# A change to a kernel

A Trainium2 kernel in raw Bass. Each change is traced through the code before it is run; then its result is given, and at the end why.

## The inputs

From the reference program:

~~~python
D_MODEL = 1024
BATCH = 1
SEQ = 512
DEPTH = 2
CHUNK = 64
N_B_LAYERS = DEPTH // 2
N_A_LAYERS = DEPTH - N_B_LAYERS
SSM_EXPAND = 2
SSM_D_INNER = SSM_EXPAND * D_MODEL
SSM_HEAD_DIM = 64
SSM_HEADS = SSM_D_INNER // SSM_HEAD_DIM
SSM_GROUPS = 8
SSM_HEADS_PER_GROUP = SSM_HEADS // SSM_GROUPS
SSM_STATE = 128
SSM_CONV = 4
SSM_CONV_DIM = SSM_D_INNER + 2 * SSM_GROUPS * SSM_STATE
SSM_IN_DIM = 2 * SSM_D_INNER + 2 * SSM_GROUPS * SSM_STATE + SSM_HEADS
SSD_CHUNK = CHUNK
DT_MIN = 0.001
DT_MAX = 0.1
DIFF_HEAD_DIM = 64
DIFF_V_DIM = 2 * DIFF_HEAD_DIM
DIFF_HEADS = D_MODEL // DIFF_V_DIM
DIFF_WIDTH = DIFF_HEADS * DIFF_V_DIM
KV_DIM = DIFF_HEADS * 2 * DIFF_HEAD_DIM + DIFF_WIDTH
Q_BLOCK = 128
ALIBI_MAX_EXP = 8.0
EPS = 1e-5
DEPTH_2 = 1
N_META = 16
D_MIX = D_MODEL
D_POOL = D_MIX // 4
POOL_WINDOWS = (2, 4, 8, 16)
POOL_GROUPS = len(POOL_WINDOWS)
POOL_GW = D_POOL // POOL_GROUPS
D_CONV = D_MIX // 4
CONV_K = 31
D_RNN = D_MIX - D_POOL - D_CONV
RG_HEADS = 8
def setup_inputs(seed=0):
    out = dict(first_inputs(seed))
    for name, value in second_inputs(seed + 1).items():
        if name != "x":
            out[name + "_2"] = value
    return out
def setup_inputs(seed=0):
    import zlib
    import numpy as np
    out = dict(_drawn_inputs(seed))
    spreads = {}
    factors = {'a_conv_b': 4.003,
     'kv_norm_g': 2.69,
     'b_norm_g': 2.713,
     'b_sub_g': 3.797,
     'convb_dw_b_2': 5.932,
     'convb_ln_g_2': 3.73,
     'convb_ln_b_2': 8.0,
     'rg_b_a_2': 62.382,
     'rg_b_x_2': 36.152}
    for name, (base, spread) in spreads.items():
        noise = np.random.default_rng([zlib.crc32(name.encode()), seed]).standard_normal(out[name].shape)
        drawn = base * np.exp(spread * noise) if base else spread * noise
        out[name] = __import__('jax').numpy.asarray(drawn.astype(out[name].dtype))
    for name, factor in factors.items():
        out[name] = (out[name] * factor).astype(out[name].dtype)
    return out
~~~

## The kernel

This version passes the check below. Parts that the changes do not touch are left out, as marked.

~~~python
import math
from contextlib import ExitStack
import concourse.bass as bass
from concourse import mybir
ALU = mybir.AluOpType
ACT = mybir.ActivationFunctionType
AX = mybir.AxisListType
F32 = mybir.dt.float32
F32R = mybir.dt.float32r
P = 128
D = 1024
KT = D // P
# ... lines 13 to 17 left out
GROUPS = 8
# ... lines 19 to 33 left out
U_MLP = U_OUT2 + 8
UP_PLAIN = 4
U_DOWN = U_MLP + UP_PLAIN
U_LAST = U_DOWN + 16
U_END = U_LAST + 16
PAIRS = (6, 8)
PAIR0 = (0, 6)
USED = GROUPS
# ... lines 42 to 79 left out
class Lin:
    def __init__(self, c, k=0, reg=None):
        self.c, self.k, self.reg = c, k, reg
    def __add__(self, n):
        return Lin(self.c + n, self.k, self.reg)
    def __sub__(self, n):
        return self + (-n)
    def __mul__(self, n):
        return Lin(self.c * n, self.k * n, self.reg)
    @property
    def half(self):
        assert self.k % 2 == 0
        return Lin(self.c // 2, self.k // 2, self.reg)
    @property
    def par(self):
        assert self.k % 2 == 0
        return self.c % 2
    @property
    def v(self):
        return self.c if self.reg is None or self.k == 0 else self.reg * self.k + self.c
# ... lines 100 to 122 left out
def build(nc, t):
    with ExitStack() as ctx:
# ... lines 125 to 127 left out
        w_hi = sb("w_hi", [P, 2, KT, P], F32R)
        w_lo = sb("w_lo", [P, 2, KT, P], F32R)
# ... lines 130 to 188 left out
        x_tok = place(NT, D, at=0)
# ... lines 190 to 246 left out
        def slots(a, q, w):
            a = a[:, :].rearrange("p (h k m) -> p h k m", h=2, k=4)
            return {"A": a, "Q": blocks_of(q[:, :]),
                    "PR": w[:, 1, :, :].rearrange("p (k a) m -> p k a m", a=2),
                    "U": w[:, 0, 0:4, :], "D": w[:, 0, 4:8, :]}
        s_hi = slots(over("pair_hi", 12032, 1024), over("q_hi", 0, 512, base=mixw_at), w_hi)
        s_lo = slots(over("pair_lo", 13056, 1024), over("q_lo", 512, 512, base=mixw_at), w_lo)
        top[0] = 6 * T2 + 2 * SEQ
        osb = place(NT, D)
        gout = place(D)
        scratch = place(NT, SEQ)
        S = {}
        for name in (
            "anorm_in par_in con_in tab_in x_in0 x_in1 x_in2 x_in3 meta_in lam_in dist_in bd_in pw_in raw0 raw1 ab_in acs_out gout_in out0 out1 "
            "hi_ready lo_ready unit_done acc_read part_done "
            "act_own dve_own pool_own seg_ready relu_done "
            "consts_set warm_set x_tp x_hi x_lo x_cpv x_cpa dtw_ready xsum_ready xsd_ready rs_ready rb_ready rt_ready "
            "dt_done dt_pre dt_x dt_row dt_exp dt_tok dt_acs dt_tp tok_ready gt_ready tap_ready "
            "pre_silu silu_done mexp_ready dec_ready e_ready tpx_ready cb_ready bt_ready xw_ready m_ready "
            "st_ready s_ready y_ready u_ready gsq_ready gadd_ready gst_ready gsr_ready gsd_ready grs_ready grb_ready un_ready uh_ready "
            "ul_ready "
            "sq_ready ss_ready nst_ready ah_ready al_ready nsd_ready nrs_ready nrb_ready nrt_ready bh_ready bl_ready "
            "sc_ready scs_ready mx_ready ex_ready w_ready wt_tp wt_ready v_half sg_ready o_ready osd_ready "
            "on_ready ont_ready og_ready oh_ready ol_ready "
            "meta_sq s2_ready r1_ready rr_ready "
            "bg_ready tap0_ready dw_ready ln_tp ln_sd ln_shift ln_ready lnb_tp cs_ready pwm_ready xc0_ready "
            "sp_done tanh_done ln_stat xc_ready rg_ready rga_ready at_ready m2_ready mu_ready scan_ready ge_ready yc_ready "
            "pool_ready poolm_ready yf_ready yh_ready yl_ready half_hi half_lo "
            "lam_sum lam_exp sp_pre sp_exp "
            "ft_ready fh_ready fl_ready left_add left_sq left_ready right_add right_done osum_ready ors_ready left_done left_end out_done").split():
            S[name] = ctx.enter_context(nc.semaphore(name))
        for name, before in (("w_raw0", "x_in0"), ("w_raw1", "x_in1"), ("w_sum", "xw_ready"), ("w_hi", "mexp_ready"),
                             ("w_lo", "bt_ready"), ("w_pe", "tpx_ready"), ("w_kept", "dec_ready"), ("w_relu", "gsd_ready"),
                             ("w_added", "s_ready"), ("t_sum", "u_ready"), ("t_hi", "gsr_ready"), ("half_read", "st_ready"),
                             ("res_ready", "un_ready")):
            S[name] = S[before]
        block = ctx.enter_context(nc.Block())
        def bank(i):
            return psum[:, i, :]
        def acc(m):
            return psum[:, m.par, :]
        def acc2(m):
            return psum[:, 2 * m.par:2 * m.par + 2, 0:HALF2]
        def wide_block(w, u):
            return w[:, u.par, :, :].rearrange("p (k a) m -> p k (a m)", k=2)
        def first_values(m):
            return m.reg is None and m.c == M_ATT + 1
        def value_bank(m, half):
            return bank(2) if half and first_values(m) else acc(m + half)
        def value_block(w, u):
            return w[:, u.par, :, :].rearrange("p (k a) m -> p k (a m)", k=4)
        def halves(v):
            return v.rearrange("p (a b) -> p a b", a=2)
        def stat_at(c, n=NT, rows=P):
            return stat[0:rows, c:c + n]
        pe_count, raw_count = {}, {}
        for half in range(2):
            for i in range(PAIRS[half]):
                q = PAIR0[half] + i
                raw_count[q] = 1 + sum(raw_count.get((j, i % 2), 0) for j in range(q))
                raw_count[q, i % 2] = 1
                if i:
                    for name, p in (("M1", q), ("M4", q - 1), ("M6", q), ("M2", q), ("M5", q), ("M7", q), ("M3", q)):
                        pe_count[name, p] = len(pe_count) + 1
                else:
# ... lines 312 to 318 stand in the diff
            return S[f"w_raw{(q - PAIR0[q >= PAIR0[1]]) % 2}"], 16 + 16 * raw_count[q]
# ... lines 320 to 328 stand in the diff
            return S["w_relu"], USED + 2 * q + 1 + ("C11", "C21").index(name)
        def on_added(name, q):
            return S["w_added"], USED + 2 * q + 1 + ("C22", "C12").index(name)
        def raw_of(q):
            return pair_raw[(q - PAIR0[q >= PAIR0[1]]) % 2].rearrange("p (h k) a m -> p h k a m", h=2)
        X_SUM, X_SD, X_RS = 0, 4, 8
        G_SD, G_RS, DEC = 12, 16, 20
        G_SUM = X_SUM
        A_MX, A_NB, A_SUM, A_RC = 28, 36, 44, 52
        O_SUM, O_SD, O_RS = 60, 64, 68
        O_LEFT, O_BIAS = G_SD, G_RS
        LAM, SLOPE, EA, LAMS = 72, 73, 74, 94
        N_SD, N_RS, N_R2 = 76, 82, 88
        O_INV = 94
        @block.sync
        def _(sp):
            def load(u, w, k0, col):
                if u.reg is not None or u.c >= 2:
                    sp.wait_ge(S["lo_ready"], (u - 1).v)
                src = w.rearrange("(k p) m -> p k m", p=P)[:, k0:k0 + KT, ds(col.v, P)]
                sp.dma_start(w_raw[:, u.par, :, :], src).then_inc(S[f"raw{u.par}"], 16)
            def group(g, j0=0):
                for j, c in list(enumerate(ssd_cols(g)))[j0:]:
                    load(g * 6 + (U_MAMBA + j), t["a_w_in"], 0, c)
            sp.dma_start(ident, t["consts"][:, K_ID:K_ID + P]).then_inc(S["con_in"], 16)
            for i in range(4):
                if i == 1:
                    load(Lin(U_MAMBA), t["a_w_in"], 0, ssd_cols(Lin(0))[0])
                if i == 3:
                    sp.dma_start(wdt, t["w_dt"]).then_inc(S["raw0"], 16)
                sp.dma_start(x_tok[:, :, 256 * i:256 * i + 256], t["x"].rearrange("(t p) d -> p t d", p=P)
                             [:, :, 256 * i:256 * i + 256]).then_inc(S[f"x_in{i}"], 16)
            group(Lin(0), 1)
            group(Lin(1))
            with sp.Fori(0, 3) as i:
                group(Lin(2, 2, i))
                group(Lin(3, 2, i))
            for k in range(2):
                for m in range(4):
                    load(Lin(U_WOUT + 4 * k + m), t["a_w_out"], k * KT, Lin(m * P))
            with sp.Fori(0, 2) as i:
                for k in range(2):
                    for m in range(2):
                        load(Lin(U_WOUT + 8 + 2 * k + m, 4, i), t["a_w_out"], k * KT, Lin(4 + m, 2, i) * P)
            def head(n):
                u = n * 4 + U_ATT
                k, q, v = head_slots(n)
                load(u + k, t["w_kv"], 0, n * P)
                for j in (q, *v) if q < v[0] else (*v, q):
                    if j == q:
                        load(u + q, t["b_w_in"], 0, n * P)
                    elif odd_head(n):
                        load(u + j, t["b_w_in"], 0, (n + (j - 3)) * P + D)
                    else:
                        load_values(u + j, j - v[0], n * P + D)
            def load_values(u, part, col):
                sp.wait_ge(S["lo_ready"], (u - 1).v)
                src = t["w_kv"].rearrange("(k p) m -> p k m", p=P)[:, 4 * part:4 * part + 4, ds(col.v, 2 * P)]
# ... lines 387 to 413 left out
            def load_pair(q):
                i = q - PAIR0[q >= PAIR0[1]]
                src = t["w_up_2"].rearrange("(k p) m -> p k m", p=P)
                c0 = P * (UP_PLAIN + 2 * q if q < PAIR0[1] else 16 + 2 * i)
                sp.dma_start(pair_raw[i % 2].rearrange("p k a m -> p k (a m)"), src[:, :, c0:c0 + 2 * P]
                             ).then_inc(on_raw(q)[0], 16)
            def load_pairs(qs):
                for q in qs:
                    sp.wait_ge(*on_lo("D", q - 2))
# ... lines 423 to 426 left out
            sp.wait_ge(S["lo_ready"], U_DOWN)
            load_pair(1)
            load_pairs(range(2, PAIR0[1]))
            sp.wait_ge(*on_lo("D", 5))
            for m in range(8):
                for k in range(2):
                    load(Lin(U_DOWN + 2 * m + k), t["w_down_2"], k * KT, Lin(m * P))
                if m == 2:
                    sp.wait_ge(*on_lo("D", 4))
                    load_pair(PAIR0[1])
            sp.wait_ge(S["lo_ready"], U_LAST)
            load_pair(PAIR0[1] + 1)
            load_pairs(range(PAIR0[1] + 2, PAIR0[1] + PAIRS[1]))
            sp.wait_ge(*on_lo("D", 13))
            for n in range(16):
                u = Lin(U_LAST + n)
# ... lines 443 to 501 left out
        def _(pe):
            mm, tp = nc.tensor.matmul, nc.tensor.transpose
            def tile_of(u, m, xh, xl, wide, k0=0, first=True, last=True, ks=range(KT), ready=None,
# ... lines 505 to 516 left out
                for i, k in enumerate(ks):
                    if ready is not None:
                        pe.wait_ge(S[ready[0]], ready[1] + i)
                    for n, (wv, xv) in enumerate(((w_hi, xh), (w_hi, xl), (w_lo, xh))):
# ... lines 521 to 678 left out
            def wout_first(j, k, ks=range(KT)):
                u = Lin(U_WOUT + 4 * k + j)
                pe.wait_ge(S["lo_ready"], (u + 1).v)
                for n in ks:
                    for i, (wv, xv) in enumerate(((w_hi, b_hi), (w_hi, b_lo), (w_lo, b_hi))):
# ... lines 684 to 734 left out
            def pair_values(u, m, part, tiles):
                pe.wait_ge(S["lo_ready"], (u + 1).v)
                for c in tiles:
# ... lines 738 to 740 left out
                    for k in range(4):
                        for n, (xv, wv) in enumerate(((a_hi, w_hi), (a_lo, w_hi), (a_hi, w_lo))):
# ... lines 743 to 826 left out
            def bout(p, half, j, ks=range(4)):
# ... lines 828 to 831 left out
                for k in ks:
                    x = KT + 4 * half + k
                    for n, (wv, xv) in enumerate(((w_hi, b_hi), (w_hi, b_lo), (w_lo, b_hi))):
# ... lines 835 to 948 left out
                tile_of(m + U_OUT2, m + M_OUT2, b_hi, b_lo, False, 0, True, True, *(part or (range(KT),)), lo=lo)
            u, m = Lin(U_OUT2), Lin(M_OUT2)
            pe.wait_ge(S["acc_read"], m.c - 1)
            pe.wait_ge(S["hi_ready"], u.c + 1)
            for i, k in enumerate((2, 3, 0, 1, 4, 5, 6, 7)):
                if k < 4:
                    pe.wait_ge(S["yf_ready"], i + 1)
                else:
                    pe.wait_ge(S["yc_ready"], k - 3)
                ins = mm(acc(m), w_raw[:, u.par, k, :], yf[k] if k < 4 else xc[:, k - 4, META:T2],
                         start=(i == 0), stop=(i == KT - 1), skip_group_check=True)
            ins.then_inc(S["unit_done"], 1)
            out2(Lin(1), (2, 3, 0, 1), ("yl_ready", KT + 1), True, False)
            out2(Lin(1), (4, 5, 6, 7), ("yl_ready", KT + 5), False, True)
            out2(Lin(2), range(4), lo="half_lo")
            out2(Lin(2), range(4, KT))
            out2(Lin(3))
            with pe.Fori(0, 2) as i:
                m = Lin(4, 2, i)
                out2(m)
                out2(m + 1)
            def product(name, q, wh, wl, xh, xl, out, first):
                for k in range(4):
                    for i, (wv, xv) in enumerate(((wh, xh), (wh, xl), (wl, xh))):
                        ins = mm(out, wv[:, k, :], xv[:, k, :], start=(first and k == 0 and i == 0),
                                 stop=(k == 3 and i == 2), skip_group_check=True)
                ins.then_inc(on_pe(name, q)[0], 1)
            def pair_a(q):
                return bank(2 + q % 2)[:, 0:256]
            def x_block(v, k, j):
                return v[:, 4 * k:4 * k + 4, 256 * j:256 * j + 256]
            def m1(q):
                if q >= 2:
                    pe.wait_ge(*on_relu("C21", q - 2))
                pe.wait_ge(*on_lo("A", q))
                product("M1", q, s_hi["A"][:, 0], s_lo["A"][:, 0], x_block(a_hi, 0, 0), x_block(a_lo, 0, 0),
                        pair_a(q), True)
            def m4(q):
                pe.wait_ge(*on_added("C22", q))
                pe.wait_ge(*on_lo("D", q))
                if q == 0:
                    pe.wait_ge(S["t_sum"], USED + T_LOW[4])
                product("M4", q, s_hi["D"], s_lo["D"], t_hi[3], t_lo[3], pair_a(q), False)
            def m5(q):
                pe.wait_ge(*on_lo("PR", q))
                if q == PAIR0[q >= PAIR0[1]]:
                    pe.wait_ge(S["acc_read"], M_DOWN if q == 0 else M_DOWN + 8)
                else:
                    pe.wait_ge(*on_added("C12", q - 1))
                if q == 0:
                    pe.wait_ge(S["t_sum"], USED + T_LOW[1])
                product("M5", q, s_hi["PR"][:, :, 1], s_lo["PR"][:, :, 1], t_hi[0], t_lo[0], bank(0)[:, 0:256], True)
            def pairs(half):
                for i in range(PAIRS[half]):
                    q = PAIR0[half] + i
                    m1(q)
                    if i:
                        m4(q - 1)
# ... lines 1007 to 1012 stand in the diff
                    if i:
                        m5(q)
                    pe.wait_ge(*on_kept("U2", q))
                    product("M7", q, s_hi["PR"][:, :, 0], s_lo["PR"][:, :, 0], t_hi[2], t_lo[2], pair_a(q), False)
                    pe.wait_ge(*on_lo("U", q))
                    pe.wait_ge(*on_kept("M5", q))
                    product("M3", q, s_hi["U"], s_lo["U"], x_block(a_hi, 1, 1), x_block(a_lo, 1, 1),
                            bank(0)[:, 0:256], False)
                m4(q)
            tile_of(Lin(U_MLP), Lin(M_MLP), a_hi, a_lo, False, ready=("al_ready", KT + 1))
            pe.wait_ge(S["ss_ready"], 3 * (KT - 1))
            sums(bank(7), ssq, TOKENS1, S["nst_ready"])
            tile_of(Lin(U_MLP + 1), Lin(M_MLP + 1), a_hi, a_lo, False)
            tile_of(Lin(U_MLP + 2), Lin(M_MLP + 2), a_hi, a_lo, False, ks=range(4))
            pe.wait_ge(S["nrs_ready"], 3)
            spread(bank(4), stat_at(N_RS), TOKENS1, S["nrb_ready"])
            tile_of(Lin(U_MLP + 3), Lin(M_MLP + 3), a_hi, a_lo, False, ks=range(4), mark=S["half_read"])
            tile_of(Lin(U_MLP + 2), Lin(M_MLP + 2), a_hi, a_lo, False, ks=range(4, KT))
            tile_of(Lin(U_MLP + 3), Lin(M_MLP + 3), a_hi, a_lo, False, ks=range(4, KT))
            pairs(0)
            pe.wait_ge(*on_relu("C11", PAIR0[1] - 1))
            pe.wait_ge(S["fl_ready"], KT)
            with pe.Fori(0, 4) as i:
                for m in (Lin(0, 2, i), Lin(1, 2, i)):
                    for k in range(2):
                        if k == 0 and m.c == 1:
                            pe.wait_ge(*on_added("C12", PAIR0[1] - 1))
                        if k == 1 and m.c == 0:
                            pe.wait_ge(S["fl_ready"], 16)
                        tile_of(m * 2 + (U_DOWN + k), m + M_DOWN, b_hi, b_lo, False, k * KT, k == 0, k == 1)
            pairs(1)
            def residual_end():
                for j in range(4):
                    mm(bank(NT - 1)[:, P * j:P * j + P], res_scaled[:, j, :], ident,
                       is_transpose=True, start=(j == 0), stop=False, skip_group_check=True)
            def down(n, i):
                f, u, k0 = n // 8, Lin(U_LAST + n), 2 * (n % 8)
                wh, wl = wide_block(w_hi, u), wide_block(w_lo, u)
                for k in range(2):
                    for w, b in ((wh, b_hi), (wh, b_lo), (wl, b_hi)):
                        ins = mm(bank(4 * (1 - f) + i), b[:, k0 + k, P * i:P * i + P], w[:, k, :],
                                 start=(k0 + k == 0 and w is wh and b is b_hi and (f, i) != (1, NT - 1)),
                                 stop=(k0 + k == 2 * KT - 1 and w is wl), skip_group_check=True)
                return ins
            for n in range(14):
                if n == 8:
                    pe.wait_ge(S["res_ready"], USED + 1)
                    residual_end()
                pe.wait_ge(S["lo_ready"], U_LAST + n + 1)
                if n < 8:
                    pe.wait_ge(S["fl_ready"], 16 + 2 * n + 2)
                for i in range(NT):
                    ins = down(n, i)
                ins.then_inc(S["unit_done"], 1)
            for tiles in ((0, 1), (2,), (3,)):
                for n in (14, 15):
                    pe.wait_ge(S["lo_ready"], U_LAST + n + 1)
# ... lines 1070 to 1076 left out
        def _(act):
            own = Steps(act, S["act_own"])
            ac = nc.scalar.activation
            def hi(u):
                act.wait_ge(S[f"raw{u.par}"], (u.half * 16 + 16).v)
                if u.reg is not None or u.c >= 2:
                    act.wait_ge(S["unit_done"], (u - 1).v)
                ac(w_hi[:, u.par, :, :], w_raw[:, u.par, :, :], ACT.Copy).then_inc(S["hi_ready"], 1)
# ... lines 1085 to 1120 left out
            root(stat_at(X_SD), stat_at(X_SUM), eps1, 1.0 / D, S["xsd_ready"])
# ... lines 1122 to 1269 left out
            root(stat_at(N_SD), bank(7)[:, 0:NT], eps1, 1.0 / D, S["nsd_ready"])
# ... lines 1271 to 1365 left out
            ac(stat[0:META, N_SD + 4:N_SD + 5], bank(5)[0:META, 0:1], ACT.Sqrt, scale=1.0 / D,
               bias=eps2[0:META, :]).then_inc(S["nsd_ready"], 1)
            root(stat_at(N_SD), bank(7)[:, 0:NT], eps1, 1.0 / D, S["nsd_ready"])
            act.wait_ge(S["r1_ready"], 1)
            root(stat_at(N_SD), stat_at(N_R2), eps2, 1.0 / D, S["nsd_ready"])
# ... lines 1371 to 1415 left out
            for n in range(11):
# ... lines 1417 to 1429 left out
                if n in GATE_STEPS:
                    gate_sigmoids(GATE_STEPS.index(n))
# ... lines 1432 to 1465 left out
            def out2_tile(m):
                if m.reg is None and m.c == 0:
# ... lines 1468 to 1470 left out
                    for i, ready in ((0, "half_hi"), (1, "hi_ready")):
                        ac(w_hi[:, u.par, 4 * i:4 * i + 4, :], w_raw[:, u.par, 4 * i:4 * i + 4, :], ACT.Copy
# ... lines 1473 to 1495 left out
            def slot_free(name, q):
                half = int(q >= PAIR0[1])
                if q > PAIR0[half]:
                    act.wait_ge(*on_pe({"Q": "M6", "A": "M2", "PR": "M7", "U": "M3", "D": "M4"}[name], q - 1))
                elif name in ("Q", "A"):
                    if half:
                        act.wait_ge(*on_pe("M2", q - 1))
                else:
                    u = (U_DOWN, U_LAST)[half]
                    act.wait_ge(S["unit_done"], u - 1 if name == "PR" else u)
            def pair_hi(name, q):
                slot_free(name, q)
                if name in ("A", "D"):
                    act.wait_ge(*on_raw(q))
                    src = raw_of(q)[:, :, :, 0, :] if name == "A" else raw_of(q)[:, 1, :, 1, :]
                else:
                    act.wait_ge(*on_sum(name, q))
                    src = {"PR": sum_pr, "Q": sum_q, "U": sum_u}[name]
                ac(s_hi[name], src, ACT.Copy).then_inc(on_hi(name, q)[0], 1)
            def keep(name, q):
                if name == "M1":
                    act.wait_ge(*on_pe("M1", q))
                    if q == PAIR0[1]:
                        act.wait_ge(S["acc_read"], M_DOWN + 7)
                    elif q:
                        act.wait_ge(*on_relu("C11", q - 1))
                    out, v = bank(1)[:, 0:256], bank(2 + q % 2)[:, 0:256]
                elif name == "U2":
                    act.wait_ge(*on_pe("M6", q))
                    if q:
                        act.wait_ge(*on_added("C12", q - 1))
                    out, v = keep_u2, bank(2 + q % 2)[:, 0:256]
                else:
                    act.wait_ge(*on_pe("M5", q))
                    if q:
                        act.wait_ge(*on_added("C22", q - 1))
                    out, v = keep_m5, bank(0)[:, 0:256]
                ac(out, v, ACT.Copy).then_inc(on_kept(name, q)[0], 1)
            def first_row(q):
                act.wait_ge(*on_pe("M2", q))
                act.wait_ge(S["fl_ready"], UP_PLAIN + 2 * max(q - 1, 0))
                if q == 1:
                    act.wait_ge(S["t_sum"], USED + T_LOW[1])
                ac(fts[q % 2][:, 0, 0:256], bank(1)[:, 0:256], ACT.Relu).then_inc(on_relu("C11", q)[0], 1)
            def second_row(q):
                act.wait_ge(*on_pe("M4", q))
                ac(fts[q % 2][:, 1, 0:256], bank(2 + q % 2)[:, 0:256], ACT.Relu, scale=-1.0
                   ).then_inc(on_relu("C21", q)[0], 1)
            def right_columns(q):
                act.wait_ge(*on_added("C12", q))
                v = fts[q % 2][:, :, 256:512]
                own.mark(ac(v, v, ACT.Relu))
            def row_of(q):
                return UP_PLAIN + 2 * q if q < PAIR0[1] else 2 * (q - PAIR0[1])
            def squares_high(q):
                act.wait_ge(*on_relu("C21", q))
                ac(b_hi[:, row_of(q):row_of(q) + 2, 0:SEQ], fts[q % 2], ACT.Square).then_inc(S["act_own"], 1)
                own.n += 1
            def squares(q):
                own.wait()
                ac(fts[q % 2], fts[q % 2], ACT.Square).then_inc(S["fh_ready"], 2)
            def pairs(half):
                n, q0 = PAIRS[half], PAIR0[half]
                for i in range(n):
                    q = q0 + i
                    if half == 1 and i == 0:
                        keep("M1", q)
                    pair_hi("U", q)
                    if i:
                        keep("M1", q)
                        second_row(q - 1)
                    pair_hi("D", q)
                    if i:
                        right_columns(q - 1)
# ... lines 1570 to 1597 stand in the diff
            act.wait_ge(S["t_sum"], USED + 1)
            for k in range(4):
                ins = ac(t_f32[0][:, k, :], t_f32[0][:, k, :], ACT.Copy, scale=par[:, C_MLP + k:C_MLP + k + 1])
            ins.then_inc(S["t_hi"], 1)
            def turned_hi(i):
                act.wait_ge(S["t_sum"], USED + T_SUM[i])
                ac(t_hi[i - 1], t_f32[i - 1], ACT.Copy).then_inc(S["t_hi"], 1)
            hi(Lin(U_MLP + 2))
            act.wait_ge(S["nst_ready"], 5)
            root(stat_at(N_SD), bank(7)[:, 0:NT], eps2, 1.0 / D, S["nsd_ready"])
            up(0)
            turned_hi(2)
            turned_hi(3)
            hi(Lin(U_MLP + 3))
# ... lines 1612 to 1623 stand in the diff
            with act.Fori(0, 7) as i:
                hi(Lin(U_DOWN + 2, 2, i))
                hi(Lin(U_DOWN + 3, 2, i))
            for name in ("Q", "A", "PR"):
                pair_hi(name, PAIR0[1])
            pairs(1)
            with act.Fori(0, 4) as i:
                hi(Lin(U_LAST + 2, 2, i))
                hi(Lin(U_LAST + 3, 2, i))
            for n in (10, 11):
                hi(Lin(U_LAST + n))
                for i in (2 * n - 20, 2 * n - 19):
                    act.wait_ge(S["left_add"], i + 1)
                    ac(scratch[:, i, :], osb[:, i, 0:SEQ], ACT.Square, accum_out=stat_at(O_LEFT + i, 1)
                       ).then_inc(S["left_sq"], 1)
            for n in range(12, 16):
                hi(Lin(U_LAST + n))
            act.wait_ge(S["left_ready"], 1)
            for i in range(NT):
                if i < NT - 1:
                    act.wait_ge(S["right_add"], i + 1)
                    v = osb[:, i, SEQ:D]
                else:
                    act.wait_ge(S["right_done"], i + 1)
                    v = bank(i)
                own.mark(ac(scratch[:, i, :], v, ACT.Square, accum_out=stat_at(O_SUM + i, 1)))
                root(stat_at(O_SD + i, 1), stat_at(O_SUM + i, 1), stat_at(O_BIAS + i, 1), 1.0 / D, S["osum_ready"])
            act.wait_ge(S["ors_ready"], NT)
            act.wait_ge(S["left_ready"], 2)
            ac(osb[:, NT - 1, 0:SEQ], osb[:, NT - 1, 0:SEQ], ACT.Copy, scale=stat_at(O_RS + NT - 1, 1)
               ).then_inc(S["left_end"], 1)
        @block.vector
        def _(dve):
            own = Steps(dve, S["dve_own"])
            tt, ts, stt, cp = (nc.vector.tensor_tensor, nc.vector.tensor_scalar, nc.vector.scalar_tensor_tensor,
                               nc.vector.tensor_copy)
            def f32(v):
                return v.bitcast(F32)
            def lo(u):
                dve.wait_ge(S["hi_ready"], (u + 1).v)
                tt(w_lo[:, u.par, :, :], w_raw[:, u.par, :, :], f32(w_hi[:, u.par, :, :]), ALU.subtract
                   ).then_inc(S["lo_ready"], 1)
            def whole(u):
                dve.wait_ge(S["hi_ready"], (u + 1).v)
                nc.vector.memset(bnag[:, u.c % NT, 0:1], 0.0).then_inc(S["lo_ready"], 1)
            def log1p_start(e, w, z, z2, out):
                own.mark(ts(w, e, 2.0, None, ALU.add))
                own.mark(nc.vector.reciprocal(w, w))
                own.mark(tt(z, e, w, ALU.mult))
                own.mark(tt(z2, z, z, ALU.mult))
                own.mark(ts(out, z2, 1.0 / (2 * LOG1P_TERMS + 1), None, ALU.mult))
            def log1p_terms(z2, out, ks):
                for k in ks:
                    own.mark(stt(out, out, 1.0 / (2 * k + 1), z2, ALU.add, ALU.mult))
            def log1p_end(z, mx, out):
                own.mark(stt(out, out, 1.0, z, ALU.add, ALU.mult))
                own.mark(stt(out, out, 2.0, mx, ALU.mult, ALU.add))
            nc.vector.memset(rt[:, 0:P + 256], 0.0).then_inc(S["warm_set"], 1)
# ... lines 1682 to 2241 left out
            for n in range(11):
# ... lines 2243 to 2256 left out
                long_taps(TAPS.get(n, 0))
# ... lines 2258 to 2283 left out
            def out2_tile(m):
# ... lines 2285 to 2289 left out
                if m.reg is None and m.c == 0:
                    u = Lin(U_OUT2 + 2)
                    for i, (hi, ready) in enumerate((("half_hi", "half_lo"), ("hi_ready", "lo_ready"))):
                        dve.wait_ge(S[hi], u.c + 1 if i else 1)
                        tt(w_lo[:, u.par, 4 * i:4 * i + 4, :], w_raw[:, u.par, 4 * i:4 * i + 4, :],
                           f32(w_hi[:, u.par, 4 * i:4 * i + 4, :]), ALU.subtract).then_inc(S[ready], 1)
                else:
                    lo(m + (U_OUT2 + 2))
                add_squares(m, SEQ, KT)
                dve.wait_ge(S["ah_ready"], (m + (KT + 1)).v)
                stt(row(a_lo, m, 0, SEQ), row(h, m, META, T2), par[:, ds((m + C_MLP).v, 1)],
                    f32(row(a_hi, m, 0, SEQ)), ALU.mult, ALU.subtract).then_inc(S["al_ready"], 1)
            out2_tile(Lin(0))
            out2_tile(Lin(1))
            with dve.Fori(0, 3) as i:
                own.enter(i, 2)
                out2_tile(Lin(2, 2, i))
                out2_tile(Lin(3, 2, i))
                own.leave(3)
            def pair_sums(q, names):
                v = raw_of(q)
                for name in names:
                    if q:
                        dve.wait_ge(*on_lo(name, q - 1))
                    if name == "PR":
                        dve.wait_ge(*on_raw(q))
                        tt(sum_pr, v[:, 0], v[:, :, :, 1, :].rearrange("p h k m -> p k h m"), ALU.add
                           ).then_inc(S["w_sum"], 1)
                    elif name == "Q":
                        dve.wait_ge(*on_sum("PR", q))
                        tt(sum_q, sum_pr[:, :, 1, :], v[:, 0, :, 0, :], ALU.add).then_inc(S["w_sum"], 1)
                    else:
                        dve.wait_ge(*on_sum("Q", q))
                        tt(sum_u, sum_q, v[:, 1, :, 0, :], ALU.add).then_inc(S["w_sum"], 1)
            def pair_lo(name, q):
                dve.wait_ge(*on_hi(name, q))
                v = raw_of(q)
                src = {"PR": sum_pr, "Q": sum_q, "U": sum_u, "D": v[:, 1, :, 1, :], "A": v[:, :, :, 0, :]}[name]
                tt(s_lo[name], src, f32(s_hi[name]), ALU.subtract).then_inc(S["w_lo"], 1)
            def row_of(q):
                return UP_PLAIN + 2 * q if q < PAIR0[1] else 2 * (q - PAIR0[1])
            def b_pair(q):
                dve.wait_ge(S["fh_ready"], UP_PLAIN + 2 * q + 2)
                m = row_of(q)
                tt(b_lo[:, m:m + 2, 0:SEQ], fts[q % 2], f32(b_hi[:, m:m + 2, 0:SEQ]), ALU.subtract
                   ).then_inc(S["fl_ready"], 2)
            def add_c22(q):
                dve.wait_ge(*on_pe("M7", q))
                dve.wait_ge(*on_kept("M5", q))
                stt(fts[q % 2][:, 1, 256:512], bank(2 + q % 2)[:, 0:256], -1.0, keep_m5, ALU.mult, ALU.subtract
                    ).then_inc(S["w_added"], 1)
            def add_c12(q):
                dve.wait_ge(*on_pe("M3", q))
                tt(fts[q % 2][:, 0, 256:512], bank(0)[:, 0:256], keep_u2, ALU.add).then_inc(S["w_added"], 1)
            def pairs(half):
                n, q0 = PAIRS[half], PAIR0[half]
                for i in range(n):
                    q = q0 + i
                    pair_lo("U", q)
                    if i < n - 1:
                        pair_sums(q + 1, ("PR",))
# ... lines 2351 to 2369 stand in the diff
            def scaled_minus(i, k0, j):
                for k in range(4):
                    ins = stt(t_f32[i - 1][:, k, :], h[:, k0 + k, META + 256 * j:META + 256 * j + 256],
                              gfm[:, k0 + k:k0 + k + 1], t_f32[0 if i == 2 else 1][:, k, :], ALU.mult, ALU.subtract)
                t_step(ins)
            def t_low(i):
                dve.wait_ge(S["t_hi"], USED + T_HIGH[i])
                t_step(tt(t_lo[i - 1], t_f32[i - 1], f32(t_hi[i - 1]), ALU.subtract))
            def plain_low(m):
                dve.wait_ge(S["fh_ready"], m + 1)
                tt(b_lo[:, m, 0:SEQ], fts[0][:, m % 2, :], f32(b_hi[:, m, 0:SEQ]), ALU.subtract
                   ).then_inc(S["fl_ready"], 1)
            dve.wait_ge(S["acc_read"], M_MLP)
            t_step(tt(t_f32[0], h[:, 0:4, META:META + 256], h[:, 0:4, META + 256:T2], ALU.subtract))
            dve.wait_ge(S["t_hi"], USED + 2)
            scaled_minus(2, 4, 1)
            lo(Lin(U_MLP + 2))
            dve.wait_ge(S["nsd_ready"], 5)
            nc.vector.reciprocal(stat_at(N_RS), stat_at(N_SD)).then_inc(S["nrs_ready"], 1)
            dve.wait_ge(S["t_sum"], USED + 2)
            scaled_minus(3, 0, 0)
            t_low(2)
            plain_low(0)
            lo(Lin(U_MLP + 3))
            t_low(3)
            dve.wait_ge(S["t_sum"], USED + T_LOW[3])
            scaled_minus(4, 4, 0)
# ... lines 2397 to 2406 stand in the diff
            pairs(0)
            dve.wait_ge(S["nrt_ready"], 2)
            own.mark(tt(stat_at(N_R2), stat_at(N_RS), stat_at(N_RS), ALU.mult))
            own.mark(tt(stat_at(O_INV, 1), stat_at(N_SD + NT - 1, 1), stat_at(N_SD + NT - 1, 1), ALU.mult))
            own.mark(nc.vector.reciprocal(inv_row, rt[:, SEQ - P:SEQ]))
            for m in range(8):
                u = U_DOWN + 2 * m
                if m < 7:
                    lo(Lin(u + 2))
                else:
                    pair_sums(PAIR0[1], ("PR", "Q", "U"))
                    for name in ("Q", "A", "PR"):
                        pair_lo(name, PAIR0[1])
                dve.wait_ge(S["unit_done"], u + 2)
                part = fts[0][:, 0, :]
                tt(part, acc(Lin(M_DOWN + m)), rt[:, 0:SEQ], ALU.mult).then_inc(S["acc_read"], 1)
                dve.wait_ge(S["acc_read"], M_DOWN + m + 1)
                own.mark(tt(h[:, m, META:T2], h[:, m, META:T2], part, ALU.add))
                if m < 7:
                    lo(Lin(u + 3))
            pairs(1)
            blocks = [(m, i, q) for m in range(KT) for i in range(4) for q in range(4)]
            def turn_residual(count):
                for _ in range(count):
                    m, i, q = blocks.pop(0)
                    n = NT if m < 4 else NT - 1
                    own(nc.vector.transpose(
                        osb[32 * q:32 * q + 32, 0:n, P * m + 32 * i:P * m + 32 * i + 32],
                        h[32 * i:32 * i + 32, m, META:META + P * n].rearrange("p (t q c) -> p q t c", t=n, c=32)[:, q, :, :]))
            for n in range(2, 16):
                lo(Lin(U_LAST + n))
                if n == 3:
                    tt(res_scaled, h[:, 4:8, META + SEQ - P:T2], inv_row.unsqueeze(1).to_broadcast([P, 4, P]), ALU.mult
                       ).then_inc(S["res_ready"], 1)
                if n in (10, 11):
                    if n == 10:
                        own.wait()
                        dve.wait_ge(S["unit_done"], U_LAST + 8)
                    for i in (2 * n - 20, 2 * n - 19):
                        stt(osb[:, i, 0:SEQ], bank(4 + i), stat_at(N_R2 + i, 1), osb[:, i, 0:SEQ], ALU.mult, ALU.add
                            ).then_inc(S["left_add"], 1)
                if n == 12:
                    dve.wait_ge(S["left_sq"], NT)
                    own.mark(ts(stat_at(O_BIAS), stat_at(O_LEFT), 1.0 / D, EPS2, ALU.mult, ALU.add))
                    inv, last = stat_at(O_INV, 1), stat_at(O_BIAS + NT - 1, 1)
                    ts(last, last, inv, inv, ALU.mult, ALU.mult).then_inc(S["left_ready"], 1)
                    dve.wait_ge(S["gout_in"], 16)
                    stt(osb[:, NT - 1, 0:SEQ], osb[:, NT - 1, 0:SEQ], inv, gout[:, 0:SEQ], ALU.mult, ALU.mult
                        ).then_inc(S["left_ready"], 1)
                turn_residual({10: 6, 11: 6, 12: 7}.get(n, 10 if n < 10 else 9 if n < 15 else 11))
            assert not blocks
            own.wait()
            def add_right(i):
                dve.wait_ge(S["right_done"], i + 1)
                stt(osb[:, i, SEQ:D], bank(i), stat_at(N_R2 + i, 1), osb[:, i, SEQ:D], ALU.mult, ALU.add
                    ).then_inc(S["right_add"], 1)
            add_right(0)
            add_right(1)
            for i in range(NT):
# ... lines 2466 to 2468 left out
                v = osb[:, i, SEQ:D] if i < NT - 1 else bank(i)
                stt(osb[:, i, SEQ:D], v, stat_at(O_RS + i, 1), gout[:, SEQ:D], ALU.mult, ALU.mult
# ... lines 2471 to 2476 left out
def ssd_cols(g):
    return [g * P + 2 * DINNER, g * P + (2 * DINNER + D), g * 256 + DINNER, g * 256 + (DINNER + P),
# ... lines 2479 to 2502 left out
        for half in range(2):
# ... lines 2504 to 2515 left out
def kernel(**inputs):
# ... lines 2517 to 2559 left out
    t["out"] = nc.dram_tensor("out", (SEQ, D), F32, kind="ExternalOutput").ap()
    build(nc, t)
    r = run_bass_kernel_spmd(nc, [arrays], core_ids=[0])
    return r.results[0]["out"].reshape(1, SEQ, D)
~~~

## The check

Each version is built for the chip and then run in the instruction-level simulator with its race detector on. The run must end, and the outputs must be finite and agree with the reference within bounds. A version can fail by a data race, a semaphore race, a deadlock, NaN or inf, wrong values, a read of memory that it has not written, or a refusal by the build. The simulator fills memory that was never written with NaN and refuses most reads of bytes that still belong to an earlier tile.

## Change 1, to the kernel above

~~~diff
--- before.py
+++ after.py
@@ -312,7 +312,9 @@
                     for name in ("M1", "M5", "M6", "M2", "M7", "M3"):
                         pe_count[name, q] = len(pe_count) + 1
             pe_count["M4", q] = len(pe_count) + 1
-        LO_ORDER = ("Q", "A", "PR", "U", "D")
+        LO_ORDER = {0: ("A", "PR", "Q", "U", "D"), 1: ("A", "Q", "PR", "U", "D")}
+        def lo_order(q):
+            return LO_ORDER.get(q - PAIR0[q >= PAIR0[1]] if q != PAIR0[1] else -1, ("Q", "A", "PR", "U", "D"))
         def on_pe(name, q):
             return S["w_pe"], USED + pe_count[name, q]
         def on_raw(q):
@@ -320,9 +322,9 @@
         def on_sum(name, q):
             return S["w_sum"], USED + 3 * q + 1 + ("PR", "Q", "U").index(name)
         def on_hi(name, q):
-            return S["w_hi"], USED + 5 * q + 1 + LO_ORDER.index(name)
+            return S["w_hi"], USED + 5 * q + 1 + lo_order(q).index(name)
         def on_lo(name, q):
-            return S["w_lo"], USED + 5 * q + 1 + LO_ORDER.index(name)
+            return S["w_lo"], USED + 5 * q + 1 + lo_order(q).index(name)
         def on_kept(name, q):
             return S["w_kept"], USED + 3 * q + 1 + ("M1", "U2", "M5").index(name)
         def on_relu(name, q):
@@ -1007,6 +1009,8 @@
                     else:
                         m5(q)
                     pe.wait_ge(*on_kept("M1", q))
+                    if i < 2:
+                        pe.wait_ge(*on_lo("Q", q))
                     product("M6", q, s_hi["Q"], s_lo["Q"], t_hi[1], t_lo[1], pair_a(q), False)
                     product("M2", q, s_hi["A"][:, 1], s_lo["A"][:, 1], x_block(a_hi, 1, 0), x_block(a_lo, 1, 0),
                             bank(1)[:, 0:256], False)
@@ -1570,28 +1574,29 @@
                     keep("U2", q)
                     if i == 0:
                         keep("M5", q)
+                    if i == 0:
+                        pair_hi("A", q + 1)
                     if i < n - 1:
                         pair_hi("Q", q + 1)
                     if i:
                         squares_high(q - 1)
-                    if i < n - 1:
+                    if 0 < i < n - 1:
                         pair_hi("A", q + 1)
                     if i:
                         keep("M5", q)
                     if i == n - 1:
                         first_row(q)
+                        act.wait_ge(*on_pe("M7", q))
+                        hi(Lin((U_DOWN, U_LAST)[half]))
                     if i:
                         squares(q - 1)
                     if i < n - 1:
                         first_row(q)
                     if i < n - 1:
                         pair_hi("PR", q + 1)
-                u = (U_DOWN, U_LAST)[half]
-                act.wait_ge(*on_pe("M7", q))
-                hi(Lin(u))
                 right_columns(q)
                 second_row(q)
-                hi(Lin(u + 1))
+                hi(Lin((U_DOWN, U_LAST)[half] + 1))
                 squares_high(q)
                 squares(q)
             ac(gfm[:, :], par[:, C_MLP:C_MLP + KT], ACT.Copy, scale=-1.0).then_inc(S["t_hi"], 1)
@@ -1612,12 +1617,12 @@
             up(1)
             act.wait_ge(S["nrb_ready"], 4)
             ac(rt[:, 0:SEQ], bank(4), ACT.Square).then_inc(S["nrt_ready"], 1)
+            pair_hi("A", 0)
             turned_hi(4)
             act.wait_ge(S["half_read"], USED + 1)
             ac(t_hi[0], t_f32[0], ACT.Copy).then_inc(S["t_hi"], 1)
+            pair_hi("PR", 0)
             pair_hi("Q", 0)
-            pair_hi("A", 0)
-            pair_hi("PR", 0)
             up(2)
             up(3, lambda: keep("M1", 0))
             pairs(0)
@@ -2351,19 +2356,18 @@
                     pair_lo("D", q)
                     if i < n - 1:
                         pair_sums(q + 1, ("Q", "U"))
-                        pair_lo("Q", q + 1)
-                        pair_lo("A", q + 1)
+                        for name in ("A", "Q") if i == 0 else ("Q", "A"):
+                            pair_lo(name, q + 1)
                     if 0 < i < n - 1:
                         b_pair(q - 1)
                     add_c22(q)
                     if i == n - 1:
-                        b_pair(q - 1)
+                        lo(Lin((U_DOWN, U_LAST)[half]))
                     else:
                         pair_lo("PR", q + 1)
                     add_c12(q)
-                u = (U_DOWN, U_LAST)[half]
-                lo(Lin(u))
-                lo(Lin(u + 1))
+                b_pair(q - 1)
+                lo(Lin((U_DOWN, U_LAST)[half] + 1))
                 b_pair(q)
             def t_step(ins):
                 ins.then_inc(S["t_sum"], 1)
@@ -2397,10 +2401,10 @@
             plain_low(1)
             dve.wait_ge(S["t_sum"], USED + T_SUM[4])
             pair_sums(0, ("PR", "Q", "U"))
-            pair_lo("Q", 0)
             pair_lo("A", 0)
             t_low(1)
             pair_lo("PR", 0)
+            pair_lo("Q", 0)
             t_low(4)
             plain_low(2)
             plain_low(3)
~~~

### Trace

1. Hunks in diff order.
 - The order table for `w_hi`/`w_lo` becomes a function `lo_order(q)`.
 - `on_hi`/`on_lo` index through it.
 - PE gains a wait on `on_lo("Q", q)` before M6 for `i < 2`.
 - ACT `pairs`: `A` of pair q+1 precedes `Q` at i = 0, and `hi(U_DOWN or U_LAST)` moves before `squares(q-1)` in the last trip.
 - ACT prologue: `pair_hi("A", 0)` moves before `turned_hi(4)`, and `PR` goes before `Q`.
 - DVE `pairs`: A/Q order at i = 0, first `lo` before `add_c12`, `b_pair(q-1)` after it.
 - DVE prologue: order A, PR, Q.

2. Values of `lo_order`. PAIR0 = (0, 6). q=0 gives key 0: A, PR, Q, U, D. q=1 gives key 1: A, Q, PR, U, D. q=2..5 give keys 2..5, the default Q, A, PR, U, D. q=6 is forced to -1, the default. q=7 gives key 1. q=8..13 are default. The `if/else` binds as the first argument of `get`, so the default tuple always applies.

3. Does ACT increment `w_hi` in that order? Pair 0: A, PR, Q in the prologue, then U, D at i = 0. Pair 1: `if i == 0: pair_hi("A")`, then Q, then PR at the trip's end. The old A call is now guarded by `0 < i < n - 1`, so A is issued once. Pairs 2..5: Q, A, PR. Pair 6: the loop `("Q", "A", "PR")`. Pair 7: i = 0 of half 1, so A, Q, PR. All match step 2.

4. Does DVE increment `w_lo` likewise? Pair 0: A, PR, Q, then U, D. Pair 1: the tuple `("A", "Q")` at i = 0, then PR. Pairs 2..5: Q, A, then PR. Pair 6: Q, A, PR. Pair 7: A, Q, PR. All match. Each name still appears once, so pair q occupies USED+5q+1..USED+5q+5 and D stays last. The sync waits on `on_lo("D", ...)` keep their values and still cover every raw reader.

5. Could PE read a slot before it is split? At q=0, M1 waits A (USED+1), M5 waits PR (USED+2), and M6 now waits Q (USED+3). At q=1, M1 waits USED+6, M6 waits Q at USED+7, and m5 waits PR at USED+8. At q=2, M1 waits A at USED+12, which implies Q at USED+11, and no extra wait is needed. For q=6 the added wait is redundant; for q=7 it is present because i = 1. M2 uses A, already waited. M7 uses PR, waited in m5. M3 and M4 wait U and D.

6. Slot reuse at i = 0: `pair_hi("A", 1)` waits M2(0), and `pair_hi("Q", 1)` waits M6(0). PE reaches M6 and M2 needing kept M1 and lo Q(0), both produced earlier in ACT and DVE order. DVE has lo A(1) after sums Q, U (1), which wait lo Q(0) (USED+3) and lo U(0) (USED+4), already issued. No cycle. Lo A(1) waits hi A(1), whose M2 wait also protects `s_lo["A"]`.

7. Sum buffers: `pair_sums(1, ("PR",))` waits lo PR(0) at USED+2, the last outside reader of `sum_pr`; the two later DVE readers are the Q and U chain, whose Q sum is awaited before U. `sum_q` is rewritten after lo Q(0), and its other reader, sum U(0), completed before hi U(0), which DVE awaited in `pair_lo("U", 0)`. Ordered.

8. Last trip, half 0, q=5. `slot_free` uses `u - 1` for PR and `u` for U and D, so U_DOWN shares parity 1 with PR; U_DOWN+1 shares parity 0 with U and D. ACT `hi(Lin(U_DOWN))` follows a wait on M7(5), the last reader of PR. Could M7 depend on something ACT now does later? It needs kept U2(5), m5(5) with C12(4), and lo PR(5). All precede. The raw load needs lo D(5) and earlier `lo_ready`, all issued before. No cycle.

9. DVE: `add_c22(5)` waits M7 and kept M5, then `lo(U_DOWN)` waits hi_ready U_DOWN+1, which comes from ACT before `squares(4)`. Then `add_c12(5)` waits M3(5), which needs lo U and kept M5. `b_pair(4)` waits fh 4+8+2 = 14, from `squares(4)`, which waits only ACT's own counter. ACT `right_columns(5)` waits C12(5), now before `b_pair(4)`. `second_row(5)` waits M4(5), which needs C22(5), before the moved `lo`. Then `hi(U_DOWN+1)` follows M4, hence M3. All progress.

10. Does delaying `b_pair(q-1)` starve anyone? `first_row(5)` wants fl 4+8 = 12, from b_pair(0..3), already run in trips 1..4. The PE down product wants fl 8, then 16 after both late pairs. `first_row(6)` wants 14, reached by b_pair(4). In half 1, `first_row(13)` wants 28, from b_pair(11) in trip 6; `b_pair(12)` gives 30 and `b_pair(13)` 32, matching `16 + 2 * n + 2` for n=6, 7. The fts halves for q=5 and q=4 differ in `q % 2`, so the delayed read of `fts[0]` meets no write to `fts[1]`; the next `fts[0]` write is DVE's `part`, behind the `own.mark` waits that come after `b_pair(4)` and `b_pair(5)`.

11. PSUM: `add_c12(5)` reads bank 0 later. PE's first down group with `m.c == 1` waits C12(5); the `m.c == 0` group is behind `on_relu("C11", 5)`, which frees bank 1. Half 1's down writes banks 4..7 for f=0. No new collision appears.

12. Prologue. `pair_hi("A", 0)` waits only `on_raw(0)` because `slot_free` for A at q=0 has no wait. It formerly followed ACT's waits T_SUM[4] and `half_read`. Could its overlay, `over("pair_hi", 12032, 1024)`, still be read? The remaining guards are `nrb_ready` 4 and the earlier `up(0)`, `up(1)` and turned waits; these place PE past every out2 tile. The bytes formerly in that region are in left-out lines. This stays an unproved dependence, with no printed conflicting reader.

13. Progress in the prologue: ACT `PR` waits sum PR(0) and unit_done U_DOWN-1, and PE reaches that from lo(U_MLP+3), already issued. DVE lo A(0), `t_low(1)` (needs ACT's t_hi[0] copy, before PR), PR, Q, `t_low(4)`. The order of `t_sum` steps is unchanged, so the T_LOW constants hold. Raw(0) is needed by DVE before `t_low(1)` in both versions, so the earlier ACT wait closes no printed cycle.

14. Weighing: counts, slot reuse and the moved `hi`/`lo` pairs all close. The riskiest new access is M6 reading Q when A leads it; `pe.wait_ge(*on_lo("Q", q))` closes it. The second is the earlier write of the A slot over an unprinted region, a possible data race without printed support. The forecast is that this version passes.

Verdict before the run: it passes the check (chance of passing: 80 in 100).

### Result

The version passed the check. It also gave the right result on a Trainium2 chip.

## Why change 1 passed

A near version failed with a data race:

~~~text
RaceCondition: Single-core race (core 0)
READ(q_lo_58) without proper synchronization with prior op WRITE(q_lo_58) which is DVE instruction #1054, but this READ is only synchronized with DVE instructions through #1053.
Prior Instruction I-9509 : DVE TensorTensor wait:S[mexp_ready]>=11 out=[dt.float32r@q_lo_58_set:[[512, 128], [1, 512]]] in=[dt.float32@arena_set+1024:[[14248, 128], [1, 512]], dt.float32@q_hi_56_set:[[512, 128], [1, 512]]] op=AluOpType.subtract  update:S[bt_ready]++1
[cut]
~~~

From that version to this one:

~~~diff
--- before.py
+++ after.py
@@ -1010,4 +1010,6 @@
                         m5(q)
                     pe.wait_ge(*on_kept("M1", q))
+                    if i < 2:
+                        pe.wait_ge(*on_lo("Q", q))
                     product("M6", q, s_hi["Q"], s_lo["Q"], t_hi[1], t_lo[1], pair_a(q), False)
                     product("M2", q, s_hi["A"][:, 1], s_lo["A"][:, 1], x_block(a_hi, 1, 0), x_block(a_lo, 1, 0),
~~~

The riskiest place is M6, which reads `s_hi["Q"]` and `s_lo["Q"]`. PE has no wait on Q there in the near version, nor had it in the kernel before the change. In the kernel before the change Q came first, so `pe.wait_ge(*on_lo("A", q))` covered it: at q=0, Q was increment 9 of `w_lo` and A was 10, with `USED` = 8.

Now pair 0 runs A, PR, Q, numbered 9, 10, 11. M1 waits 9 and M5 waits 10, so neither covers Q. For pair 1, M1 waits 14 for A, Q is 15, and `m5` waits 16 only after M6, but `m4(0)` runs before M6 and waits `on_added("C22", 0)`, which DVE issues after lo Q(1), so Q is covered there. `if i < 2: pe.wait_ge(*on_lo("Q", q))` closes pair 0; at pair 1, and at pair 7, which has the order of pair 1, it is redundant. From q=2 to q=6, and from q=8 on, Q is again ahead of A.

The near version lacks that wait. Its message names a write of `q_lo_58` by a subtract that waits `mexp_ready` >= 11. `w_hi` reuses `mexp_ready` and `w_lo` reuses `bt_ready`, and 8 + 0 + 1 + 2 = 11, so this is lo Q of pair 0. The reader is ordered only through #1053, one DVE instruction short of #1054. The message as cut does not name the reader, but M6 is the only printed PE product that reads `s_lo["Q"]`, and the one wait added in front of it is the whole difference between the versions, so it is M6 of pair 0.

The deciding rule comes from the code: a wait for a count on one semaphore covers no later increment of that semaphore. The message confirms it.

The trace in hindsight. The forecast was right. Step 5 decided it: it recounted the waits against the new order and found Q at q=0 waited by the added wait; the near version's run shows that q=0 is uncovered without it. Step 7 has a false detail: it calls the Q and U sums two later readers of `sum_pr`. Only the Q sum reads `sum_pr`, since the U sum reads `sum_q`, and in pair 0 both sums run before lo PR(0). Its conclusion still holds, because DVE awaits the Q sum before it issues the U sum. Step 12 rested on left-out lines about what earlier held the `over("pair_hi", 12032, 1024)` region; the simulator pass found no race there, and the chip run gave the right result. Step 11 leaned on the unprinted parity of `M_DOWN`, though the wait on `on_added("C12", PAIR0[1] - 1)` fits it.

To carry over. When a change reorders the increments of one shared counting semaphore, recount for each consumer whether its last wait still reaches the increment of every buffer it reads, in particular buffers that were covered only because they came earlier in the order.
